# A change to a kernel

A Trainium2 kernel in Tile. Each change is traced through the code before it is run; then its result is given, and at the end why.

## The inputs

From the reference program:

~~~python
D_MODEL = 1024
BATCH = 1
SEQ = 512
DEPTH = 1
POOL_WINDOWS = (2, 4, 8, 16)
POOL_GROUPS = 4
POOL_GROUP_DIM = 128
POOL_WIDTH = POOL_GROUPS * POOL_GROUP_DIM
ATTN_HEADS = 8
ATTN_HEAD_DIM = 128
ATTN_WIDTH = ATTN_HEADS * ATTN_HEAD_DIM
KV_DIM = ATTN_HEAD_DIM
IDX_HEADS = 4
IDX_DIM = 64
TOPK_MAX = 256
Q_BLOCK = 128
N_BUCKETS = 32
MAX_DISTANCE = 128
N_MEM = 256
MEM_HEADS = 4
MEM_HEAD_DIM = 128
MEM_WIDTH = MEM_HEADS * MEM_HEAD_DIM
D_FF = -(-8 * D_MODEL // (3 * 256)) * 256
EPS = 1e-6
IN_SPLITS = (POOL_WIDTH, ATTN_WIDTH, KV_DIM, KV_DIM, IDX_HEADS * IDX_DIM, IDX_DIM, IDX_HEADS, D_MODEL, D_MODEL)
IN_WIDTH = sum(IN_SPLITS)
DEPTH_2 = 2
HEAD_DIM = 64
ATTN_WIDTH_2 = D_MODEL
N_Q_HEADS = ATTN_WIDTH_2 // HEAD_DIM
N_KV_HEADS = N_Q_HEADS // 4
Q_PER_KV = N_Q_HEADS // N_KV_HEADS
KV_WIDTH = N_KV_HEADS * HEAD_DIM
WINDOW = 128
ATTN_BLOCK = 128
D_INNER = D_MODEL
SSM_HEAD_DIM = 64
N_SSM_HEADS = D_INNER // SSM_HEAD_DIM
N_SSM_GROUPS = 2
D_STATE = 128
def setup_inputs(seed=0):
    out = dict(first_inputs(seed))
    for name, value in second_inputs(seed + 1).items():
        if name != "x":
            out[name + "_2"] = value
    return out
def setup_inputs(seed=0):
    import zlib
    import numpy as np
    out = dict(_drawn_inputs(seed))
    spreads = {}
    factors = {'norm_mix_post': 3.158,
     'pool_scale': 2.955,
     'norm_mem_pre': 3.69,
     'norm_mem_post': 3.562,
     'norm_ffn_pre': 3.335,
     'norm_ffn_post': 4.828,
     'conv_b_2': 7.653,
     'd_skip_2': 3.964,
     'ssm_norm_w_2': 24.552,
     'sinks_2': 4.912}
    for name, (base, spread) in spreads.items():
        noise = np.random.default_rng([zlib.crc32(name.encode()), seed]).standard_normal(out[name].shape)
        drawn = base * np.exp(spread * noise) if base else spread * noise
        out[name] = __import__('jax').numpy.asarray(drawn.astype(out[name].dtype))
    for name, factor in factors.items():
        out[name] = (out[name] * factor).astype(out[name].dtype)
    return out
~~~

## The kernel

This version passes the check below. Parts that the changes do not touch are left out, as marked.

~~~python
import math
from contextlib import ExitStack
import numpy as np
import concourse.bass as bass
from concourse import mybir
F32 = mybir.dt.float32
F32R = mybir.dt.float32r
AF = mybir.ActivationFunctionType
ALU = mybir.AluOpType
P = 128
S = 512
D = 1024
KD = D // P
NEG = -1.0e30
D_FF = 2816
KF = D_FF // P
ALPHA = 4.0 ** 0.25
SLOPES = [2.0 ** (-0.5 * h) for h in range(1, 17)]
VEC = {}
def _vec_layout():
    off = 0
    for name, n in (
# ... lines 23 to 32 left out
NVEC = _vec_layout()
TAIL = {"mix": 4, "ffn": 4, "l0": 5, "l1": 3}
class Unit:
    def __init__(self, tiles):
        self.tiles = tiles
    def __getitem__(self, idx):
        c = idx[1]
        o = c.start // S
        return self.tiles[o][:, c.start - o * S : c.stop - o * S]
class Kern:
    SLOTS = {"G": 34, "R": 34, "acc": 2, "sq": 2, "ht": 2, "rs": 2}
    HALVES = (slice(0, 256), slice(256, 512))
    def __init__(self, ctx, tc, aps):
        self.ctx, self.tc, self.nc, self.a = ctx, tc, tc.nc, aps
        pool = lambda name, **kw: ctx.enter_context(tc.tile_pool(name=name, **kw))
        self.cp = pool("const", bufs=1)
        self.wp = pool("wts", bufs=3)
        self.rp = pool("acts", bufs=1)
        self.sp = pool("small", bufs=1)
        self.pp = pool("psum", bufs=1, space=bass.MemoryType.PSUM)
        self.dp = pool("scratch", bufs=1, space=bass.MemoryType.DRAM)
        self.n = 0
        self.head = None
    def nm(self, s):
        self.n += 1
        return f"{s}_{self.n}"
    def f(self, tag, dt=F32):
        return self.rp.tile([P, S], dt, tag=tag, bufs=self.SLOTS[tag], name=self.nm(tag))
    def r(self, tag):
        return self.f(tag, F32R)
    def s(self, tag, shape, bufs=1, dt=F32):
        return self.sp.tile(list(shape), dt, tag=tag, bufs=bufs, name=self.nm(tag))
    def ps(self, tag="mm"):
        return self.pp.tile([P, S], F32, tag=tag, bufs={"mm": 4, "lg": 2, "tr": 2}[tag], name=self.nm("ps" + tag))
    def col(self, name, j):
        off, n = VEC[name]
        return self.vec[:, off + j : off + j + 1]
    def weights(self, src, n=1024):
        nc = self.nc
        raw = self.wp.tile([P, 1024], F32, tag="wraw", bufs=3, name=self.nm("wraw"))
        nc.sync.dma_start(raw[:, :n], src)
        hi = self.wp.tile([P, 1024], F32R, tag="whi", bufs=3, name=self.nm("whi"))
        lo = self.wp.tile([P, 1024], F32R, tag="wlo", bufs=3, name=self.nm("wlo"))
        nc.scalar.copy(hi[:, :n], raw[:, :n])
        nc.vector.tensor_tensor(lo[:, :n], raw[:, :n], hi[:, :n].bitcast(F32), ALU.subtract)
        return hi, lo
    def held(self, src, tag, n=1024):
        nc = self.nc
        raw = self.wp.tile([P, 1024], F32, tag="wraw", bufs=3, name=self.nm("wraw"))
        nc.sync.dma_start(raw[:, :n], src)
        his, los = [], []
        for o in range(0, n, S):
            w = min(S, n - o)
            hi, lo = self.r(tag), self.r(tag)
            self.split(raw[:, o : o + w], hi[:, :w], lo[:, :w])
            his.append(hi)
            los.append(lo)
        return Unit(his), Unit(los)
    def split(self, src, hi, lo, scale=None):
        nc = self.nc
        if scale is None:
            nc.scalar.copy(hi, src)
            nc.vector.tensor_tensor(lo, src, hi.bitcast(F32), ALU.subtract)
        else:
            nc.scalar.activation(hi, src, AF.Copy, scale=scale)
            nc.vector.scalar_tensor_tensor(lo, src, scale, hi.bitcast(F32), ALU.mult, ALU.subtract)
    def pair(self, src, tag, scale=None, w=S):
        hi, lo = self.r(tag), self.r(tag)
        self.split(src[:, :w], hi[:, :w], lo[:, :w], scale)
        return hi, lo
    def mm3(self, out, w, xs, m=P, start=True, stop=True, woff=0):
        nc = self.nc
        whi, wlo = w
        n = len(xs)
        for k, (xh, xl) in enumerate(xs):
            c = slice(woff + k * m, woff + (k + 1) * m)
            nc.tensor.matmul(out, whi[:, c], xh, start=start and k == 0, stop=False)
            nc.tensor.matmul(out, whi[:, c], xl, start=False, stop=False)
        self.begin()
        for k, (xh, xl) in enumerate(xs):
            c = slice(woff + k * m, woff + (k + 1) * m)
            nc.tensor.matmul(out, wlo[:, c], xh, start=False, stop=stop and k == n - 1)
    def begin(self):
        if self.head is not None:
            self.pending, self.head = self.head, None
            self.pump(1)
    def units_by_k(self, units, xs, c, each=lambda k: None):
        nc = self.nc
        outs = []
        for i in range(len(units)):
            if i % 2 == 0:
                bank = self.ps()
            outs.append(bank[:, 256 * (i % 2) : 256 * (i % 2) + 256])
        n = len(xs)
        for k, (xh, xl) in enumerate(xs):
            cc = slice(k * P, (k + 1) * P)
            for i, (o, (whi, wlo)) in enumerate(zip(outs, units)):
                nc.tensor.matmul(o, whi[:, cc], xh[:, c], start=k == 0 and i % 2 == 0, stop=False, skip_group_check=True)
                nc.tensor.matmul(o, whi[:, cc], xl[:, c], start=False, stop=False, skip_group_check=True)
                nc.tensor.matmul(o, wlo[:, cc], xh[:, c], start=False, stop=k == n - 1, skip_group_check=True)
            if k == 1:
                self.begin()
            elif k > 1:
                self.pump(1)
            each(k)
        return outs
    def proj(self, src, xs, n=1024, m=P, cols=slice(0, S), w=None):
        w = w or self.weights(src, n)
        pt = self.ps()
        xs = [(a[:, cols], b[:, cols]) for a, b in xs]
        o = pt[:m, : xs[0][0].shape[1]]
        self.mm3(o, w, xs, m)
        return o
    def sumsq(self, src, acc, first, eng=None):
        nc = self.nc
        if first:
            self.last_sq = nc.scalar.activation(acc, src, AF.Square)
        else:
            t = self.f("sq")[:, : acc.shape[1]]
            self.last_sq = nc.scalar.activation(t, src, AF.Square)
            (eng or nc.gpsimd).tensor_tensor(acc, acc, t, ALU.add)
    def rstd(self, rs, acc, eps, scale=1.0):
        nc = self.nc
        pt = self.ps("tr")[:, : acc.shape[1]]
        nc.tensor.matmul(pt, self.ones, acc, start=True, stop=True)
        self.inv_sqrt(rs, pt, acc, eps, scale)
    def tanh(self, out, src, scale=1.0):
        self.ln_set = False
        self.nc.scalar.activation(out, src, AF.Tanh, scale=scale)
# ... lines 162 to 175 left out
        nc.scalar.activation(rs, rs, AF.Exp, scale=-0.5)
# ... lines 177 to 183 left out
        def half(c):
            for k in range(KD):
                self.sumsq(self.x[k][:, c], acc[:, c], k == 0, nc.vector)
            self.rstd(rs[:, c], acc[:, c], 1e-6)
            yield 1
            for k in range(KD):
                t = self.f("ht")[:, c]
                nc.vector.scalar_tensor_tensor(t, self.x[k][:, c], self.col(gname, k), rs[:, c], ALU.mult, ALU.mult)
                self.split(t, h[k][0][:, c], h[k][1][:, c])
                yield 1
        return half
    def pairs(self, tag, n=KD):
        return [(self.r(tag), self.r(tag)) for _ in range(n)]
    def pre_scale(self, gname, h, rows=False):
        nc = self.nc
        acc = self.f("acc")
        rs = self.s("rt", (P, 4), 2) if rows else self.f("G")
        def each(k, c, x):
            g = self.col(gname, k)
            hi, lo = (t[:, c] for t in h[k])
            nc.scalar.activation(hi, x, AF.Copy, scale=g)
            nc.vector.scalar_tensor_tensor(lo, x, g, hi.bitcast(F32), ALU.mult, ALU.subtract)
            self.sumsq(x, acc[:, c], k == 0, nc.vector)
        def end(c):
            if not rows:
                return self.rstd(rs[:, c], acc[:, c], 1e-6)
            pt = self.ps("tr")[:, :2]
            for i in range(2):
                nc.tensor.matmul(pt[:, i : i + 1], acc[:, c][:, i * P : (i + 1) * P], self.ones[:, :1], start=True, stop=True)
            b = c.start // P
            self.inv_sqrt(rs[:, b : b + 2], pt, self.s("ru", (P, 2), 2), 1e-6)
        return each, end, rs
    def pump(self, n=99):
        for _ in range(n):
            if next(self.pending, None) is None:
                break
    def tail(self, load, mm, use, chain, n, hold=False):
        full = slice(0, S)
        a, b = self.HALVES
        steps = [(j, full) for j in range(KD - n)] + [(j, a) for j in range(KD - n, KD)]
        steps += [(j, b) for j in range(KD - n, KD)]
        ws = {}
# ... lines 226 to 240 left out
    def post_norm(self, gname, eps, otag, src, each, end=None, late=4):
        nc = self.nc
        acc, rs = self.f("acc"), self.f("rs")
        os_ = [self.f(otag) for _ in range(KD)]
        def use(j, c, pt):
            nc.scalar.activation(os_[j][:, c], pt, AF.Copy, scale=self.col(gname, j))
            self.sumsq(pt, acc[:, c], j == 0, nc.vector if j >= late else None)
        def chain(c):
            self.rstd(rs[:, c], acc[:, c], eps)
            yield 1
            for k in range(KD):
                t, x = os_[k][:, c], src(k, c)
                nc.vector.tensor_tensor(t, t, rs[:, c], ALU.mult)
                nc.vector.tensor_tensor(x, x, t, ALU.add)
                each(k, c, x)
                if k < KD - 1:
                    yield 1
            if end is not None:
                end(c)
            yield 1
        return use, chain
    def load_x(self):
        xs = []
        for k in range(KD):
            t = self.f("G")
            self.nc.sync.dma_start(t, self.a["xT"][k])
            xs.append(t)
        return xs
    def load(self, name, shape, eng=None, tag=None):
        t = self.cp.tile(list(shape), F32, tag=tag or name, name=name)
        (eng or self.nc.scalar).dma_start(t, self.a[name])
        return t
    def consts(self):
        nc, a = self.nc, self.a
        self.ln_set = True
        nc.scalar.preload_act_table_set("natural_log_exp_and_others")
        self.vec = self.load("vecs", [P, NVEC])
        self.ones = self.cp.tile([P, P], F32, tag="ones", name="ones")
        nc.vector.memset(self.ones, 1.0 / D)
        self.epst = {}
        for i, v in enumerate((1e-6, 4e-6, 1e-5, 4e-5)):
            t = self.cp.tile([P, 1], F32, tag=f"eps{i}", name=f"eps{i}")
            nc.vector.memset(t, v)
            self.epst[v] = t
    def consts2(self):
        eng = self.nc.sync
        self.ident = self.load("ident", [P, P], eng)
        self.cmask = self.load("cmask", [P, P], eng)
        self.invc = self.load("invc", [P, 64], eng)
    def bias_tables(self):
        nc, a = self.nc, self.a
        tab = self.load("table", [32, 8])
        self.v1 = self.dp.tile([8, 640], F32, tag="t1", name="t1")
        self.tv = self.dp.tile([8, P, 640], F32, tag="ts", name="ts")
# ... lines 295 to 302 left out
    def bias_rows(self, i):
        rows = slice(32 * i, 32 * i + 32)
        dst = self.tv[:, rows, :].rearrange("h p c -> p h c")
        self.nc.sync.dma_start(dst, self.v1[:, :].unsqueeze(0).broadcast_to([32, 8, 640]))
    def toeplitz(self, h):
        t = self.f("G")
        sap = self.tv[:, :, :]
        self.nc.scalar.dma_start(t, bass.AP(tensor=sap.tensor, offset=sap.offset + 127 + 640 * P * h, ap=[[639, P], [1, S]]))
        return t
    def topk_scores(self, i, qi, ki, wtok):
        nc = self.nc
        N = (i + 1) * P
# ... lines 315 to 331 left out
    def topk_mask(self, score):
        nc = self.nc
        N = score.shape[1]
# ... lines 335 to 354 left out
    def softmax_rows(self, pt, pr):
        nc = self.nc
        st = self.s("st", (P, 4), 8)
        mx, nm, sm, rc = (st[:, j : j + 1] for j in range(4))
        nc.vector.tensor_tensor_reduce(pr, pt, pr, 1.0, -3.0e38, ALU.add, ALU.max, mx)
        nc.vector.tensor_scalar(nm, mx, -1.0, None, ALU.mult)
        nc.scalar.activation(pr, pr, AF.Exp, bias=nm, accum_out=sm)
        nc.vector.reciprocal(rc, sm)
        nc.vector.tensor_scalar(pr, pr, rc, None, ALU.mult)
    def mixer(self):
        nc, a = self.nc, self.a
        h = self.h
        W = iter(range(32))
        unit = lambda: self.proj(a["w_in"][next(W)], h)
        first = [(self.ps(), 68, self.weights(a["w_idx"], 8 * 68))]
# ... lines 370 to 379 left out
        pt = first[0][0]
        kh, kl = self.r("R"), self.r("R")
# ... lines 382 to 397 left out
        def pool_out(g):
            pt = self.ps()
            self.mm3(pt, pwt, [pooled[g]], woff=g * P)
            t = self.f("ht")
            nc.scalar.activation(t, pt, AF.Copy, scale=self.col("pool_scale", g))
            mixed.append(self.pair(t, "R"))
# ... lines 404 to 427 left out
        pt = unit()
# ... lines 429 to 449 left out
        def logits(hd):
            tb = self.toeplitz(hd)
            prs = {}
            qh, ql = qs[hd]
            for blocks in ((2,), (0, 1), (3,)):
                bank, pts, o = self.ps("lg"), [], 0
                for i in blocks:
                    N = (i + 1) * P
                    pt = bank[:, o : o + N]
                    q = slice(i * P, N)
                    for n, (l, r) in enumerate(((qh, k[0]), (qh, k[1]), (ql, k[0]))):
                        nc.tensor.matmul(pt, l[:, q], r[:, :N], start=n == 0, stop=n == 2)
                    pts.append(pt)
                    o += N
                for i, pt in zip(blocks, pts):
                    pr = self.f("G")[:, : pt.shape[1]]
                    nc.gpsimd.tensor_tensor(pr, tb[:, 384 - P * i :], self.cmask if i == 0 else masks[i], ALU.add)
                    self.softmax_rows(pt, pr)
                    prs[i] = pr
            return prs
        def transposed(prs):
            pts = {}
            for kts in ((0,), (1, 3), (2,)):
                ptt = self.ps("tr")
                w = 0
                for kt in kts:
                    for i in range(kt, 4):
                        nc.tensor.transpose(ptt[:, w : w + P], prs[i][:, kt * P : (kt + 1) * P], self.ident)
                        w += P
                th, tl = self.pair(ptt, "G", w=w)
                w = 0
                for kt in kts:
                    n = S - kt * P
                    pts[kt] = th[:, w : w + n], tl[:, w : w + n]
                    w += n
            return pts
        def values(pts):
            pos = self.ps("mm")
            for kt in range(4):
                th, tl = pts[kt]
                ks = slice(kt * P, (kt + 1) * P)
                o = pos[:, kt * P :]
                nc.tensor.matmul(o, v[0][:, ks], th, start=kt == 0, stop=False, skip_group_check=True)
                nc.tensor.matmul(o, v[0][:, ks], tl, start=False, stop=False, skip_group_check=True)
                nc.tensor.matmul(o, v[1][:, ks], th, start=False, stop=kt == 3, skip_group_check=True)
            return self.pair(pos, "R")
        att, prs = [], None
        for hd in range(9):
# ... lines 498 to 517 left out
        def load(j):
            w = self.weights(a["w_out"][j]) if j < KD - TAIL["mix"] else self.held(a["w_out"][j], "GR"[j % 2])
            if j == 7:
                self.x = self.load_x()
            return w
        use, chain = self.post_norm("norm_mix_post", 4e-6, "R", lambda k, c: self.x[k][:, c], each, end, late=5)
        self.tail(load, lambda j, w, c: self.proj(None, merged, cols=c, w=w), use, chain, TAIL["mix"], True)
    def mem_kv(self):
        nc, a = self.nc, self.a
        self.spill = self.dp.tile([8, P, S], F32, tag="spill", name="spill")
        acc, rs = self.f("acc")[:, :256], self.f("rs")[:, :256]
        ms, pks = [], []
        def load_mem(j):
            t = self.f("R")
            nc.sync.dma_start(t, a["memT"][j])
            ms.extend((t[:, :256], t[:, 256:]))
        def square(k):
            t = self.f("R")[:, :256]
            nc.gpsimd.tensor_tensor(t if k else acc, ms[k], ms[k], ALU.mult)
            if k:
                nc.gpsimd.tensor_tensor(acc, acc, t, ALU.add)
        def raw(src):
            t = self.wp.tile([P, 1024], F32, tag="wraw", bufs=3, name=self.nm("wraw"))
            nc.sync.dma_start(t, src)
            return t
        A, B = self.HALVES
# ... lines 544 to 579 left out
        def key(j):
            t = self.f("ht")[:, :256]
            nc.vector.scalar_tensor_tensor(t, pks[j], P ** -0.5, rs, ALU.mult, ALU.mult)
            k = self.r("R")
            self.split(t, k[:, :256], k[:, 256:])
            nc.scalar.dma_start(self.spill[j], k.bitcast(F32))
# ... lines 586 to 604 left out
    def memory(self):
        nc, a = self.nc, self.a
        h, rs = self.h, self.rs
        A, B = self.HALVES
        q, att = self.pairs("G", 4), self.pairs("R", 4)
        ws = [self.weights(a["w_q_mem"][j]) for j in range(3)]
# ... lines 611 to 616 left out
        def queries(c, each=lambda k: None):
            for j, pt in enumerate(self.units_by_k(ws, h, c, each)):
                self.split(pt, q[j][0][:, c], q[j][1][:, c])
        def logits(hd, c):
            kh, kl = mk[hd]
            qh, ql = q[hd]
            bank = self.ps("lg")
            for i in range(2):
                qq = slice(c.start + i * P, c.start + i * P + P)
                for n, (l, r) in enumerate(((qh, kh), (qh, kl), (ql, kh))):
                    nc.tensor.matmul(bank[:, 256 * i : 256 * i + 256], l[:, qq], r[:, :256], start=n == 0, stop=n == 2)
            st = self.s("st4", (P, 20), 2)
            mx, nm, sm, rc = (st[:, 2 * i : 2 * i + 2] for i in range(4))
            pr = self.f("R")
            nc.vector.tensor_reduce(mx, bank.rearrange("p (b k) -> p b k", b=2), mybir.AxisListType.X, ALU.max)
            r = rs[:, c.start // P : c.start // P + 2]
            nc.vector.scalar_tensor_tensor(nm, mx, -1.0, r, ALU.mult, ALU.mult)
            parts = [pr[:, 256 * i : 256 * i + 256] for i in range(2)]
            for i, p in enumerate(parts):
                nc.scalar.activation(p, bank[:, 256 * i : 256 * i + 256], AF.Exp, bias=nm[:, i : i + 1], scale=r[:, i : i + 1], accum_out=sm[:, i : i + 1])
            nc.vector.reciprocal(rc, sm)
            for i, p in enumerate(parts):
                (nc.vector if i else nc.gpsimd).tensor_scalar(p, p, rc[:, i : i + 1], 1.0, ALU.mult, ALU.mult)
            return parts
        def values(hd, c, prs):
            ptt = self.ps("tr")
            for kt in range(2):
                for i in range(2):
                    nc.tensor.transpose(ptt[:, (2 * kt + i) * P : (2 * kt + i + 1) * P], prs[i][:, kt * P : (kt + 1) * P], self.ident)
            th, tl = self.r("ht"), self.r("sq")
            self.split(ptt, th, tl)
            pos = self.ps("mm")[:, :256]
            for kt in range(2):
                k = slice(256 * kt, 256 * kt + 256)
                vh, vl = (t[:, hd * P : (hd + 1) * P] for t in mv[kt])
                nc.tensor.matmul(pos, vh, th[:, k], start=kt == 0, stop=False)
                nc.tensor.matmul(pos, vh, tl[:, k], start=False, stop=False)
                nc.tensor.matmul(pos, vl, th[:, k], start=False, stop=kt == 1)
            self.split(pos, att[hd][0][:, c], att[hd][1][:, c])
        self.h = self.pairs("G")
        scale, end, self.rs = self.pre_scale("norm_ffn_pre", self.h)
        self.xd = self.dp.tile([KD, P, S], F32, tag="xd", name="xd")
        def each(k, c, x):
            scale(k, c, x)
            nc.scalar.dma_start(self.xd[k][:, c], x)
        def out(j, c):
            o = self.ps()[:, :256]
            self.mm3(o, wo[j // 2], [(x[:, c], y[:, c]) for x, y in att], woff=512 * (j % 2))
            use(j, c, o)
        use, chain = self.post_norm("norm_mem_post", 1e-6, "R", lambda k, c: self.x[k][:, c], each, end)
        queries(A)
        pa, pb = [logits(j, A) for j in range(4)], []
        self.pump()
        for i in range(4, 8):
            nc.sync.dma_start(kv[i].bitcast(F32), self.spill[i])
        wo = [self.held(a["w_o_mem"][0], "G")]
        queries(B, lambda k: values(k // 2, A, pa[k // 2]) if k % 2 else None)
        wo += [self.weights(a["w_o_mem"][1]), self.weights(a["w_o_mem"][2])]
        for j in range(8):
            if j == 4:
                wo.append(self.weights(a["w_o_mem"][3]))
            out(j, A)
            if j < 4:
                pb.append(logits(j, B))
        for j in range(4):
            values(j, B, pb[j])
            if j == 0:
                self.head = chain(A)
                self.begin()
        for j in range(8):
            self.pump(1)
# ... lines 688 to 690 left out
    def ffn(self):
# ... lines 692 to 694 left out
        def gate(fb, c, g, pg=None):
            pg = self.proj(a["w_gate"][fb], h) if pg is None else pg
            nc.vector.tensor_tensor(g, pg, self.rs[:, c], ALU.mult)
            t = self.f("sq")[:, c]
            self.tanh(t, g, scale=0.5)
            nc.vector.scalar_tensor_tensor(g, t, 1.0, g, ALU.add, ALU.mult)
        def up(fb, c, g, pu=None):
            pu = self.proj(a["w_up"][fb], h) if pu is None else pu
            y = self.f("sq")[:, c]
            nc.vector.tensor_tensor(y, pu, self.rs[:, c], ALU.mult)
            nc.vector.tensor_tensor(y, y, g, ALU.mult)
            self.split(y, hid[fb][0][:, c], hid[fb][1][:, c], 0.5)
        full = slice(0, S)
        hid += self.pairs("R", 2)
        g = [self.f("ht") for _ in range(2)]
        first = [self.weights(z) for z in (a["w_gate"][0], a["w_up"][0], a["w_gate"][1])]
        first.append(self.held(a["w_up"][1], "R"))
        for c in self.HALVES:
            for i, pt in enumerate(self.units_by_k(first, h, c)):
                (up if i % 2 else gate)(i // 2, c, g[i // 2][:, c], pt)
            self.pump()
        for fb in range(2, KF):
            hid += self.pairs("R" if fb < 17 else "G", 1)
            g = self.f("ht")
            gate(fb, full, g)
            up(fb, full, g)
        def load(j):
            return [self.weights(a["w_down"][j][:, c * P : min(c + 8, KF) * P], min(8, KF - c) * P) for c in (0, 8, 16)]
        def mm(j, w, cols):
            pt = self.ps()[:, : cols.stop - cols.start]
            for i, c in enumerate((0, 8, 16)):
                self.mm3(pt, w[i], [(x[:, cols], y[:, cols]) for x, y in hid[c : c + 8]], start=i == 0, stop=i == 2)
            return pt
        def src(k, c):
            t = self.s("w256", (P, 256), 9)
            nc.scalar.dma_start(t, self.xd[k][:, c])
            return t
        self.h = self.pairs("G")
        use, chain = self.post_norm("norm_ffn_post", 1e-6, "G", src,
                                    lambda k, c, t: self.split(t, self.h[k][0][:, c], self.h[k][1][:, c]))
        self.tail(load, mm, use, chain, TAIL["ffn"])
    def l2_consts(self):
        nc, a = self.nc, self.a
        self.tril = self.load("tril", [P, P], nc.sync, "cmask")
        self.dist = self.load("dist", [P, 256], nc.sync)
        self.sinks = self.load("sinks", [P, 32], nc.sync)
        self.small = self.load("small16", [16, 4], nc.sync)
        sel = self.load("sel", [48, 16], nc.sync)
        self.sel = self.cp.tile([48, 16], F32R, tag="selr", name="selr")
        nc.vector.tensor_copy(self.sel, sel)
    def hybrid(self, L):
        nc, a = self.nc, self.a
        W = a["w_in2"][L]
# ... lines 748 to 751 left out
        cw0, _ = VEC[f"conv_w{L}"]
        cwh = self.s("cwh", (P, 60))
        nc.vector.tensor_scalar(cwh, self.vec[:, cw0 : cw0 + 60], 0.5, None, ALU.mult)
        def conv(j, tag):
            y, o = self.f("ht"), self.f(tag)
            cw = lambda w: cwh[:, w * 12 + j : w * 12 + j + 1]
            pt = self.proj(W[4 + j], h)
            nc.scalar.activation(y, pt, AF.Identity, scale=cw(3), bias=cwh[:, 48 + j : 49 + j])
            for s in (1, 2, 3):
                nc.vector.scalar_tensor_tensor(y[:, s:], pt[:, : S - s], cw(3 - s), y[:, s:], ALU.mult, ALU.add)
            th = self.f("sq")
            self.tanh(th, y)
            nc.vector.scalar_tensor_tensor(o, th, 1.0, y, ALU.add, ALU.mult)
            return o
        def silu(t, pz):
            self.tanh(t, pz, scale=0.5)
            nc.vector.scalar_tensor_tensor(t, t, 1.0, pz, ALU.add, ALU.mult)
# ... lines 769 to 774 left out
        first = [self.weights(W[24 + j]) for j in range(3)]
        first.append(self.held(W[27], "R"))
        zs = [self.f("R") for _ in range(4)]
# ... lines 778 to 781 left out
        pt = self.ps("lg")[:48]
# ... lines 783 to 787 left out
        BC = [conv(8 + j, "R") for j in range(4)]
        nc.scalar.activation(e, xr, AF.Abs)
        nc.scalar.activation(e, e, AF.Exp, scale=-1.0)
# ... lines 791 to 803 left out
        nc.vector.memset(ahl.bitcast(F32), 0.0)
        self.split(acs, ahl[0:16, :], ahl[32:48, :])
        B, C = BC[:2], BC[2:]
        ptd = self.ps("tr")
        for c in range(4):
            cc = slice(c * P, (c + 1) * P)
            nc.tensor.transpose(ptd[:, c * 16 : c * 16 + 16], dtf[:, cc], self.ident[:16, :16])
            nc.tensor.transpose(ptd[:, 64 + c * 16 : 80 + c * 16], acs[:, cc], self.ident[:16, :16])
        dtt = self.s("dtt", (P, 128))
        nc.vector.tensor_copy(dtt, ptd[:, :128])
        dtok, atok = dtt[:, :64], dtt[:, 64:]
        pl = self.ps("tr")
        nc.tensor.matmul(pl[:, :64], self.ident[:, P - 1 :].broadcast_to([P, P]), atok, start=True, stop=True)
        cdec = self.s("cdec", (P, 64))
        nc.scalar.activation(cdec, pl[:, :64], AF.Exp)
        dend = self.s("dend", (P, 64))
        nc.vector.tensor_tensor(dend, pl[:, :64], atok, ALU.subtract)
        nc.scalar.activation(dend, dend, AF.Exp)
        nc.vector.tensor_tensor(dend, dend, dtok, ALU.mult)
        xs = [conv(0, "G"), conv(1, "G")]
        cb = []
        for g in range(2):
            pt = self.ps("lg")
            for c in range(4):
                cc = slice(c * P, (c + 1) * P)
                nc.tensor.matmul(pt[:, cc], B[g][:, cc], C[g][:, cc], start=True, stop=True)
            t = self.f("R")
            t3, p3 = (z.rearrange("p (c l) -> p c l", l=P) for z in (t, pt))
# ... lines 832 to 848 left out
        def tokens(g):
            for c in range(4):
                cc = slice(c * P, (c + 1) * P)
                ptx = self.ps("tr")
                for j in range(4):
                    nc.tensor.transpose(ptx[:, j * P : (j + 1) * P], xs[4 * g + j][:, cc], self.ident)
                xdt[g, c] = self.f("G")
                o = c * 16 + 8 * g
                nc.vector.tensor_tensor(d3(xdt[g, c]), d3(ptx), bc(dtok, o), ALU.mult)
                if c == 3:
                    break
                xe = self.f("ht")
                nc.vector.tensor_tensor(d3(xe), d3(ptx), bc(dend, o), ALU.mult)
                pst = self.ps("lg")
                nc.tensor.matmul(pst, bt[c][:, g * P : (g + 1) * P], xe, start=True, stop=True)
                prev = self.f("R")
                if c == 0:
                    nc.scalar.copy(prev, pst)
                else:
                    nc.vector.tensor_tensor(d3(prev), d3(prevs[g, c - 1]), bc(cdec, o), ALU.mult)
                    nc.vector.tensor_tensor(prev, prev, pst, ALU.add)
                prevs[g, c] = prev
        for j in range(2, 4):
            xs.append(conv(j, "G"))
        xs.append(conv(4, "G"))
        tokens(0)
        def decay(j):
            ee = self.f("R")
            dfs = []
            for e_ in range(2):
                hd = 2 * j + e_
                pb = self.ps("lg")
                nc.tensor.matmul(pb, self.sel[:, hd : hd + 1].broadcast_to([48, P]), ahl, start=True, stop=True)
                df = self.f("R")
                for c in range(4):
                    cc = slice(c * P, (c + 1) * P)
                    nc.scalar.activation(df[:, cc], pb[:, cc], AF.Relu, bias=atok[:, c * 16 + hd : c * 16 + hd + 1], scale=-1.0)
                rows = slice(64 * e_, 64 * e_ + 64)
                nc.scalar.activation(ee[rows, P:], pb[rows, P:], AF.Exp)
                nc.scalar.activation(df, df, AF.Exp, scale=-1.0)
                (nc.vector if e_ else nc.gpsimd).tensor_tensor(df, df, cb[hd // 8], ALU.mult)
                dfs.append(df)
            return dfs, ee
        def heads(j, ws, ee):
            g = j // 4
            pyd = self.ps("tr")
            for c in range(4):
                cc = slice(c * P, (c + 1) * P)
                for e_ in range(2):
                    hd = (2 * j + e_) % 8
                    nc.tensor.matmul(pyd[64 * e_ : 64 * e_ + 64, cc], xdt[g, c][:, hd * 64 : hd * 64 + 64], ws[e_][:, cc],
                                     start=c == 0, stop=c == 3, skip_group_check=True)
            pyo = self.ps("tr")
            for c in range(1, 4):
                cc = slice(c * P, (c + 1) * P)
                o = (j % 4) * P
                nc.tensor.matmul(pyo[:, cc], prevs[g, c - 1][:, o : o + P], C[g][:, cc], start=c == 1, stop=c == 3, skip_group_check=True)
            y = xs[j]
            nc.vector.scalar_tensor_tensor(y, y, self.col(f"d_skip{L}", j), pyd, ALU.mult, ALU.add)
            nc.vector.tensor_tensor(ee[:, P:], ee[:, P:], pyo[:, P:], ALU.mult)
            nc.vector.tensor_tensor(y[:, P:], y[:, P:], ee[:, P:], ALU.add)
        def gated_norm(g, acc):
            rs = self.f("rs")
            self.rstd(rs, acc, 4e-5, 2.0)
            for i in range(4 * g, 4 * g + 4):
                t = self.f("ht")
                nc.vector.scalar_tensor_tensor(t, xs[i], self.col(f"ssm_norm{L}", i), rs, ALU.mult, ALU.mult)
                cat[8 + i] = self.pair(t, "R")
        cat = [None] * 16
        accs = []
        ws = decay(0)
        for j in range(8):
            g = j // 4
            if j < 3:
                xs.append(conv(5 + j, "G"))
            elif j < 7:
                zs.append(self.f("R"))
                silu(zs[-1], self.proj(W[25 + j], h))
            nxt = decay(j + 1) if j < 7 else None
            if j == 3:
                tokens(1)
            heads(j, *ws)
            ws = nxt
            y = xs[j]
            nc.vector.tensor_tensor(y, y, zs[j], ALU.mult)
            if j == 6:
                gated_norm(0, accs[0])
            if j % 4 == 0:
                accs.append(self.f("acc"))
            self.sumsq(y, accs[-1], j % 4 == 0)
        top, bot = slice(0, 64), slice(64, P)
        kt = []
        for j in range(2):
            pt = self.proj(W[j], h)
            ks = [[self.r("G") for _ in range(2)] for _ in range(2)]
            for (kh, kl), r, o in zip(ks, (top, bot), (bot, top)):
                self.split(pt[r], kh[r], kl[r], 0.125)
                for t in (kh, kl):
                    nc.gpsimd.tensor_copy(t[o], t[r].bitcast(F32))
            kt.append(ks)
        vs = [self.f("G") for _ in range(2)]
        pv = [self.ps("mm") for _ in range(2)]
        for c in range(2):
            wh, wl = self.weights(W[2 + c])
            for t in range(4):
                o = pv[t // 2][:, 256 * (t % 2) : 256 * (t % 2) + 256]
                tt = slice(t * P, (t + 1) * P)
                for kk in range(4):
                    k = 4 * c + kk
                    ws = slice(256 * kk, 256 * kk + 256)
                    st = k == 0 and t % 2 == 0
                    nc.tensor.matmul(o, h[k][0][:, tt], wh[:, ws], start=st, stop=False, skip_group_check=True)
                    nc.tensor.matmul(o, h[k][0][:, tt], wl[:, ws], start=False, stop=False, skip_group_check=True)
                    nc.tensor.matmul(o, h[k][1][:, tt], wh[:, ws], start=False, stop=k == 7, skip_group_check=True)
        for v, pt in zip(vs, pv):
            nc.scalar.copy(v, pt)
        gated_norm(1, accs[1])
        def scores(t, q):
            j, e_ = divmod(t, 2)
            kh, kl = kt[j // 4][e_]
            head = (2 * (j // 4) + e_) * 4 + j % 4
            sink = self.sinks[:, 16 * L + head : 16 * L + head + 1]
            al = self.s("w256", (P, 256), 9)
            nc.gpsimd.tensor_scalar(al, self.dist, -SLOPES[head], 1.0, ALU.mult, ALU.mult)
            st = self.s("st4", (P, 20), 2)
            mx, nm, sm, rc, es = (st[:, 4 * i : 4 * i + 4] for i in range(5))
            pts, prs = [], []
            for b in range(4):
                qq = slice(b * P, (b + 1) * P)
                lo_ = max(0, b - 1) * P
                n = (b + 1) * P - lo_
                kk = slice(lo_, lo_ + n)
                if b % 2 == 0:
                    bank = self.ps("lg")
                pt = bank[:, 256 * (b % 2) : 256 * (b % 2) + n]
                nc.tensor.matmul(pt, q[e_][:, qq], kh[:, kk], start=True, stop=False)
                nc.tensor.matmul(pt, q[e_][:, qq], kl[:, kk], start=False, stop=True)
                pts.append(pt)
            for b, pt in enumerate(pts):
                n = pt.shape[1]
                pr = self.s("w256", (P, 256), 9)[:, :n]
                nc.vector.tensor_tensor_reduce(pr, pt, al[:, 256 - n :], 1.0, sink, ALU.add, ALU.max, mx[:, b : b + 1])
                prs.append(pr)
            nc.vector.tensor_scalar(nm, mx, -1.0, None, ALU.mult)
            for b in range(4):
                nc.scalar.activation(prs[b], prs[b], AF.Exp, bias=nm[:, b : b + 1], accum_out=sm[:, b : b + 1])
            nc.scalar.activation(es, nm, AF.Exp, bias=sink)
            nc.vector.tensor_tensor(sm, sm, es, ALU.add)
            nc.vector.reciprocal(rc, sm)
            for b in range(4):
                (nc.gpsimd if b % 2 else nc.vector).tensor_scalar(prs[b], prs[b], rc[:, b : b + 1], 1.0, ALU.mult, ALU.mult)
            return prs
        def transposed(prs):
            pts = []
            for half in range(2):
                ptt = self.ps("tr")
                w = 0
                for kb in (2 * half, 2 * half + 1):
                    for b in (kb, kb + 1):
                        if b > 3:
                            continue
                        src = prs[b][:, P:] if (b == kb and b > 0) else prs[b][:, :P]
                        nc.tensor.transpose(ptt[:, w : w + P], src, self.ident)
                        w += P
                pt = self.f("sq" if half else "ht")[:, :w]
                nc.scalar.copy(pt, ptt[:, :w])
                pts.append(pt)
            return pts
        def values(j, pts):
            pos = self.ps("mm")
            for kb in range(4):
                for e_ in range(2):
                    pt = pts[e_][kb // 2]
                    pt = pt[:, 256 * (kb % 2) : min(256 * (kb % 2) + 256, pt.shape[1])]
                    c = 256 * (kb % 2) + 64 * (2 * (j // 4) + e_)
                    nc.tensor.matmul(pos[64 * e_ : 64 * e_ + 64, kb * P : kb * P + pt.shape[1]], vs[kb // 2][:, c : c + 64], pt,
                                     start=kb == 0, stop=kb == 3, skip_group_check=True)
            return pos
        def queries(j):
            pt = self.proj(W[16 + j], h)
            qs = [self.r("G") for _ in range(2)]
            for t, r, o in zip(qs, (top, bot), (bot, top)):
                self.split(pt[r], t[r], t[o])
            return qs
        q = queries(0)
        gate, pts = {}, {}
        prs = None
        for t in range(17):
            j, e_ = divmod(t, 2)
            nxt = scores(t, q) if t < 16 else None
            if t:
                pts[t - 1] = transposed(prs)
            if e_ == 1:
                pz = self.proj(W[32 + j], h)
                g = gate[j] = self.f("R")
                self.tanh(g, pz, scale=0.5)
                nc.vector.scalar_tensor_tensor(g, g, 1.0, pz, ALU.add, ALU.mult)
                if j < 7:
                    q = qn
            elif j < 7:
                qn = queries(j + 1)
            if e_ == 0 and t:
                i = j - 1
                pos = values(i, (pts[2 * i], pts[2 * i + 1]))
                nc.vector.tensor_tensor(gate[i], gate[i], pos, ALU.mult)
                cat[i] = self.pair(gate[i], "R", 0.5)
            prs = nxt
        order = list(range(8, 16)) + list(range(8))
        acc, acc2, rs = self.f("acc"), self.f("acc"), self.f("rs")
        vs = [self.f("G") for _ in range(KD)]
        if L == 0:
            self.h = self.pairs("G")
        def load(j):
            return [self.weights(a["w_out2"][L][j][:, i * 1024 : i * 1024 + 1024]) for i in range(2)]
        def mm(j, w, c):
            pt = self.ps()[:, : c.stop - c.start]
            for i in range(2):
                xs_ = [(cat[q][0][:, c], cat[q][1][:, c]) for q in order[8 * i : 8 * i + 8]]
                self.mm3(pt, w[i], xs_, start=i == 0, stop=i == 1)
            return pt
        def use(j, c, pt):
            v = vs[j][:, c]
            nc.vector.scalar_tensor_tensor(v, h[j][0][:, c].bitcast(F32), ALPHA, pt, ALU.mult, ALU.add)
            nc.vector.scalar_tensor_tensor(v, h[j][1][:, c].bitcast(F32), ALPHA, v, ALU.mult, ALU.add)
            eng = nc.vector if j >= KD - 1 - L else nc.gpsimd
            if j == 0:
                eng.tensor_copy(acc[:, c], v)
            else:
                eng.tensor_tensor(acc[:, c], acc[:, c], v, ALU.add)
            self.sumsq(v, acc2[:, c], j == 0, eng)
# ... lines 1079 to 1127 left out
def _units(w):
    K, M = w.shape
    return np.ascontiguousarray(
        w.reshape(K // P, P, M // P, P).transpose(2, 1, 0, 3).reshape(M // P, P, K))
def _rows(w, n):
    K, M = w.shape
    return np.ascontiguousarray(
        w.reshape(K // P // n, n, P, M).transpose(0, 2, 1, 3).reshape(K // P // n, P, n * M))
# ... lines 1136 to 1161 left out
def layout(inp):
    A = {k: np.asarray(v) for k, v in inp.items()}
# ... lines 1164 to 1188 left out
        q, k, v, za, zs, xbc, dt = np.split(w, np.cumsum([1024, 256, 256, 1024, 1024, 1536]), axis=1)
        w2.append(np.concatenate([_units(k), _rows(v, 4), _units(xbc), _units(q[:, perm]), _units(zs), _units(za[:, perm])]))
        wdt.append(_rows(dt, KD)[0])
        wo = A["w_out_2"][l]
# ... lines 1193 to 1209 left out
def kernel(**inputs):
# ... lines 1211 to 1215 left out
    aps = {n: nc.dram_tensor(n, a.shape, mybir.dt.from_np(a.dtype), kind="ExternalInput").ap() for n, a in arrays.items()}
    aps["out"] = nc.dram_tensor("out", (KD, P, S), F32, kind="ExternalOutput").ap()
# ... lines 1218 to 1223 left out
~~~

## The check

Each version is built for the chip and then run in the instruction-level simulator with its race detector on. The run must end, and the outputs must be finite and agree with the reference within bounds. A version can fail by a data race, a semaphore race, a deadlock, NaN or inf, wrong values, a read of memory that it has not written, or a refusal by the build. The simulator fills memory that was never written with NaN and refuses most reads of bytes that still belong to an earlier tile. Tile gives a tile its slot at its first write; tiles of one tag take their slots in the order in which the code first writes them, while other ready work may be reordered; a deadlock over slots is found when the kernel is built.

## Change 1, to the kernel above

~~~diff
--- before.py
+++ after.py
@@ -53,6 +53,7 @@
         self.dp = pool("scratch", bufs=1, space=bass.MemoryType.DRAM)
         self.n = 0
         self.head = None
+        self.piece = 2 * S
     def nm(self, s):
         self.n += 1
         return f"{s}_{self.n}"
@@ -74,7 +75,9 @@
         hi = self.wp.tile([P, 1024], F32R, tag="whi", bufs=3, name=self.nm("whi"))
         lo = self.wp.tile([P, 1024], F32R, tag="wlo", bufs=3, name=self.nm("wlo"))
         nc.scalar.copy(hi[:, :n], raw[:, :n])
-        nc.vector.tensor_tensor(lo[:, :n], raw[:, :n], hi[:, :n].bitcast(F32), ALU.subtract)
+        for o in range(0, n, self.piece):
+            c = slice(o, min(o + self.piece, n))
+            nc.vector.tensor_tensor(lo[:, c], raw[:, c], hi[:, c].bitcast(F32), ALU.subtract)
         return hi, lo
     def held(self, src, tag, n=1024):
         nc = self.nc
@@ -636,7 +639,7 @@
                 nc.scalar.activation(p, bank[:, 256 * i : 256 * i + 256], AF.Exp, bias=nm[:, i : i + 1], scale=r[:, i : i + 1], accum_out=sm[:, i : i + 1])
             nc.vector.reciprocal(rc, sm)
             for i, p in enumerate(parts):
-                (nc.vector if i else nc.gpsimd).tensor_scalar(p, p, rc[:, i : i + 1], 1.0, ALU.mult, ALU.mult)
+                nc.vector.tensor_scalar(p, p, rc[:, i : i + 1], 1.0, ALU.mult, ALU.mult)
             return parts
         def values(hd, c, prs):
             ptt = self.ps("tr")
@@ -658,7 +661,7 @@
         self.xd = self.dp.tile([KD, P, S], F32, tag="xd", name="xd")
         def each(k, c, x):
             scale(k, c, x)
-            nc.scalar.dma_start(self.xd[k][:, c], x)
+            nc.sync.dma_start(self.xd[k][:, c], x)
         def out(j, c):
             o = self.ps()[:, :256]
             self.mm3(o, wo[j // 2], [(x[:, c], y[:, c]) for x, y in att], woff=512 * (j % 2))
@@ -671,13 +674,12 @@
             nc.sync.dma_start(kv[i].bitcast(F32), self.spill[i])
         wo = [self.held(a["w_o_mem"][0], "G")]
         queries(B, lambda k: values(k // 2, A, pa[k // 2]) if k % 2 else None)
-        wo += [self.weights(a["w_o_mem"][1]), self.weights(a["w_o_mem"][2])]
+        wo += [self.held(a["w_o_mem"][j], "R") for j in (1, 2, 3)]
         for j in range(8):
-            if j == 4:
-                wo.append(self.weights(a["w_o_mem"][3]))
             out(j, A)
             if j < 4:
                 pb.append(logits(j, B))
+        self.ahead = [self.weights(z) for z in (a["w_gate"][0], a["w_up"][0], a["w_gate"][1])]
         for j in range(4):
             values(j, B, pb[j])
             if j == 0:
@@ -707,8 +709,7 @@
         full = slice(0, S)
         hid += self.pairs("R", 2)
         g = [self.f("ht") for _ in range(2)]
-        first = [self.weights(z) for z in (a["w_gate"][0], a["w_up"][0], a["w_gate"][1])]
-        first.append(self.held(a["w_up"][1], "R"))
+        first = self.ahead + [self.held(a["w_up"][1], "R")]
         for c in self.HALVES:
             for i, pt in enumerate(self.units_by_k(first, h, c)):
                 (up if i % 2 else gate)(i // 2, c, g[i // 2][:, c], pt)
@@ -727,7 +728,7 @@
             return pt
         def src(k, c):
             t = self.s("w256", (P, 256), 9)
-            nc.scalar.dma_start(t, self.xd[k][:, c])
+            nc.sync.dma_start(t, self.xd[k][:, c])
             return t
         self.h = self.pairs("G")
         use, chain = self.post_norm("norm_ffn_post", 1e-6, "G", src,
@@ -872,6 +873,8 @@
             xs.append(conv(j, "G"))
         xs.append(conv(4, "G"))
         tokens(0)
+        for j in range(5, 7):
+            xs.append(conv(j, "G"))
         def decay(j):
             ee = self.f("R")
             dfs = []
@@ -882,11 +885,15 @@
                 df = self.f("R")
                 for c in range(4):
                     cc = slice(c * P, (c + 1) * P)
-                    nc.scalar.activation(df[:, cc], pb[:, cc], AF.Relu, bias=atok[:, c * 16 + hd : c * 16 + hd + 1], scale=-1.0)
+                    at = atok[:, c * 16 + hd : c * 16 + hd + 1]
+                    if e_:
+                        nc.scalar.activation(df[:, cc], pb[:, cc], AF.Relu, bias=at, scale=-1.0)
+                    else:
+                        nc.vector.tensor_scalar(df[:, cc], pb[:, cc], at, 0.0, ALU.subtract, ALU.min)
                 rows = slice(64 * e_, 64 * e_ + 64)
                 nc.scalar.activation(ee[rows, P:], pb[rows, P:], AF.Exp)
-                nc.scalar.activation(df, df, AF.Exp, scale=-1.0)
-                (nc.vector if e_ else nc.gpsimd).tensor_tensor(df, df, cb[hd // 8], ALU.mult)
+                nc.scalar.activation(df, df, AF.Exp, scale=-1.0 if e_ else 1.0)
+                nc.vector.tensor_tensor(df, df, cb[hd // 8], ALU.mult)
                 dfs.append(df)
             return dfs, ee
         def heads(j, ws, ee):
@@ -914,16 +921,48 @@
                 t = self.f("ht")
                 nc.vector.scalar_tensor_tensor(t, xs[i], self.col(f"ssm_norm{L}", i), rs, ALU.mult, ALU.mult)
                 cat[8 + i] = self.pair(t, "R")
+        top, bot = slice(0, 64), slice(64, P)
+        kt = []
+        def keys(j):
+            pt = self.proj(W[j], h)
+            ks = [[self.r("G") for _ in range(2)] for _ in range(2)]
+            for (kh, kl), r, o in zip(ks, (top, bot), (bot, top)):
+                self.split(pt[r], kh[r], kl[r], 0.125)
+                for t in (kh, kl):
+                    nc.sync.dma_start(t[o].bitcast(F32), t[r].bitcast(F32))
+            return ks
+        def token_values():
+            vs = [self.f("G") for _ in range(2)]
+            pv = [self.ps("mm") for _ in range(2)]
+            for c in range(2):
+                wh, wl = self.weights(W[2 + c])
+                for t in range(4):
+                    o = pv[t // 2][:, 256 * (t % 2) : 256 * (t % 2) + 256]
+                    tt = slice(t * P, (t + 1) * P)
+                    for kk in range(4):
+                        k = 4 * c + kk
+                        ws = slice(256 * kk, 256 * kk + 256)
+                        st = k == 0 and t % 2 == 0
+                        nc.tensor.matmul(o, h[k][0][:, tt], wh[:, ws], start=st, stop=False, skip_group_check=True)
+                        nc.tensor.matmul(o, h[k][0][:, tt], wl[:, ws], start=False, stop=False, skip_group_check=True)
+                        nc.tensor.matmul(o, h[k][1][:, tt], wh[:, ws], start=False, stop=k == 7, skip_group_check=True)
+            for v, pt in zip(vs, pv):
+                nc.scalar.copy(v, pt)
+            return vs
         cat = [None] * 16
         accs = []
         ws = decay(0)
         for j in range(8):
             g = j // 4
-            if j < 3:
-                xs.append(conv(5 + j, "G"))
-            elif j < 7:
+            if j == 0:
+                xs.append(conv(7, "G"))
+            elif j < 5:
                 zs.append(self.f("R"))
-                silu(zs[-1], self.proj(W[25 + j], h))
+                silu(zs[-1], self.proj(W[27 + j], h))
+            elif j == 5:
+                vs = token_values()
+            else:
+                kt.append(keys(j - 6))
             nxt = decay(j + 1) if j < 7 else None
             if j == 3:
                 tokens(1)
@@ -936,32 +975,6 @@
             if j % 4 == 0:
                 accs.append(self.f("acc"))
             self.sumsq(y, accs[-1], j % 4 == 0)
-        top, bot = slice(0, 64), slice(64, P)
-        kt = []
-        for j in range(2):
-            pt = self.proj(W[j], h)
-            ks = [[self.r("G") for _ in range(2)] for _ in range(2)]
-            for (kh, kl), r, o in zip(ks, (top, bot), (bot, top)):
-                self.split(pt[r], kh[r], kl[r], 0.125)
-                for t in (kh, kl):
-                    nc.gpsimd.tensor_copy(t[o], t[r].bitcast(F32))
-            kt.append(ks)
-        vs = [self.f("G") for _ in range(2)]
-        pv = [self.ps("mm") for _ in range(2)]
-        for c in range(2):
-            wh, wl = self.weights(W[2 + c])
-            for t in range(4):
-                o = pv[t // 2][:, 256 * (t % 2) : 256 * (t % 2) + 256]
-                tt = slice(t * P, (t + 1) * P)
-                for kk in range(4):
-                    k = 4 * c + kk
-                    ws = slice(256 * kk, 256 * kk + 256)
-                    st = k == 0 and t % 2 == 0
-                    nc.tensor.matmul(o, h[k][0][:, tt], wh[:, ws], start=st, stop=False, skip_group_check=True)
-                    nc.tensor.matmul(o, h[k][0][:, tt], wl[:, ws], start=False, stop=False, skip_group_check=True)
-                    nc.tensor.matmul(o, h[k][1][:, tt], wh[:, ws], start=False, stop=k == 7, skip_group_check=True)
-        for v, pt in zip(vs, pv):
-            nc.scalar.copy(v, pt)
         gated_norm(1, accs[1])
         def scores(t, q):
             j, e_ = divmod(t, 2)
@@ -996,7 +1009,7 @@
             nc.vector.tensor_tensor(sm, sm, es, ALU.add)
             nc.vector.reciprocal(rc, sm)
             for b in range(4):
-                (nc.gpsimd if b % 2 else nc.vector).tensor_scalar(prs[b], prs[b], rc[:, b : b + 1], 1.0, ALU.mult, ALU.mult)
+                nc.vector.tensor_scalar(prs[b], prs[b], rc[:, b : b + 1], 1.0, ALU.mult, ALU.mult)
             return prs
         def transposed(prs):
             pts = []
@@ -1030,6 +1043,7 @@
             for t, r, o in zip(qs, (top, bot), (bot, top)):
                 self.split(pt[r], t[r], t[o])
             return qs
+        self.piece = S
         q = queries(0)
         gate, pts = {}, {}
         prs = None
@@ -1053,6 +1067,7 @@
                 nc.vector.tensor_tensor(gate[i], gate[i], pos, ALU.mult)
                 cat[i] = self.pair(gate[i], "R", 0.5)
             prs = nxt
+        self.piece = 2 * S
         order = list(range(8, 16)) + list(range(8))
         acc, acc2, rs = self.f("acc"), self.f("acc"), self.f("rs")
         vs = [self.f("G") for _ in range(KD)]
~~~

### Trace

**Step 1. Hunks in order.**
- `__init__`: new `self.piece = 2 * S`.
- `weights`: the `lo` subtraction is cut into pieces (tags `wraw`, `whi`, `wlo`).
- Memory `logits`: the row scale goes all to Vector.
- Memory `each`: the `xd` store moves from the scalar to the sync queue.
- `wo[1..3]` become `held(..., "R")`: 3 × 4 tiles of tag R. `self.ahead` takes three `weights` sets early.
- `ffn`: `first` comes from `self.ahead`; the `xd` load moves to sync.
- `hybrid`: conv 5 and 6 run before `decay`; even heads use a Vector subtract/min; the `cb` multiply goes to Vector.
- `keys` and `token_values` move into the head loop at j = 6, 7 and j = 5; the half copy becomes a DMA; `silu` moves to j = 1..4.
- Attention row scale goes to Vector; `piece` is S during attention.

**Step 2. The pieces.** With `piece` 1024 and n = 1024, 544 or 768, `range(0, n, 1024)` gives one trip, slice 0:n, as before. With 512, n = 1024 gives 0:512 and 512:1024, and `min(o + self.piece, n)` covers any remainder. All of `lo[:, :n]` is written before a matmul reads it.

**Step 3. Decay arithmetic.** Old: relu(at − pb), then exp(−·). New, for `e_ == 0`: `tensor_scalar(df, pb, at, 0.0, ALU.subtract, ALU.min)` gives min(pb − at, 0) = −relu(at − pb), then `scale=1.0`. The values are equal. One tensor input is in PSUM (`pb`), and the pointer `at` is fp32 in SBUF (`dtt`), which is legal for Vector. Scalar also reads the `pb` bank in `ee[rows, P:]`. The Trainium skill's PSUM page makes even read-with-read by two engines in one bank × quadrant a collision; Tile serializes same-bank accesses of two engines within a tensor, so these two are ordered.

**Step 4. Convs and gates.** Is every index still there in time? `xs` gets conv 0–4, then 5 and 6, then 7 at j = 0: eight in order. `tokens(1)` at j = 3 reads `xs[4..7]`, all present. Old `silu` used `W[25+j]` for j = 3..6, so 28..31; new uses `W[27+j]` for j = 1..4, again 28..31. At j = 4, `zs[4]` was appended at j = 1; at j = 7, `zs[7]` at j = 4.

**Step 5. Names.** `vs` inside `token_values` is local and returned; `values` reads the outer `vs`, bound at j = 5 and rebound only after the attention loop. The helper's `ws` is local too, so the loop's `ws` (the decay pair) is not overwritten. `kt` receives `keys(0)` and `keys(1)`, and `scores` reads `kt[j // 4]` afterwards. `top` and `bot` are defined before the loop.

**Step 6. The key DMA.** `nc.sync.dma_start(t[o].bitcast(F32), t[r].bitcast(F32))` moves 64 partitions from one half of a tile to the other, with disjoint bytes and equal dtypes, so there is no cast on a hardware queue. `split` writes `t[r]` first, Tile orders the DMA after it, and the matmuls on `kh[:, kk]` after the DMA. The existing `nc.sync.dma_start(kv[i].bitcast(F32), self.spill[i])` shows the same F32 view of a DMA destination.

**Step 7. G slots (34) in the head loop.** h holds 16.
- Before `decay(0)`, `bt` (tag not printed) apart: xs 7 + xdt 4 + 16 = 27; j = 0 makes it 28.
- j = 3, `tokens(1)`: 16 + 8 + 8 = 32; after `heads(3)`, 28.
- j = 5, `vs`: 30.
- j = 6, `keys(0)`: 34, before `gated_norm(0)` frees xs 0..3. This is exactly full; afterwards 30.
- j = 7, `keys(1)`: 34 again. `heads(7)` then frees xdt, and `gated_norm(1)` frees four xs.
- `queries(0)` begins at 26, so two query sets fit.

Does a left-out tile of tag G stay live here? `ahl` is read up to `decay(7)`, after `keys(0)`. Its tag is not printed. Its [48, S] form and the `dt` argument of `s`, which no printed call uses, suggest the small pool. One more G tile would give 35 and a stuck build; this stays open.

**Step 8. R slots (34) in the head loop.** At j = 3: C 2, cb 2, prevs 6, zs 5 at most, decay 6, that is 21, and a few more if `bt` is R. At j = 6, with the eight `cat` tiles: about 21. There is room.

**Step 9. The held output weights.** `Unit.__getitem__` needs a slice inside one 512-column tile. `woff=512 * (j % 2)` with k = 0..3 spans 0:512 or 512:1024, so each slice stays in one tile. All four `wo` entries exist before `out(0, A)`.

R live at `out(7, A)`: att 8, `os_` 8, pb 4, held 12 = 32. The old h and `kv` remain. The passing code writes `held(..., "G")` before `queries(B)`, with x 8 and q 8 in G; 16 more for h would make 36, so h is likely not all G. If h is all R, `kv` may be in G, in whole or in part. After `queries(B)` h is free. With `kv` in G the peak of 32 fits. With only the key half in R, j = 3 gives 8 + 4 + 4 + 12 + 4 = 32 as well. Four value tiles in R would make 36 at j = 7. The declaration of `kv` is left out, so this is not decided.

**Step 10. The early FFN weights.** `self.ahead` fills all three `whi`/`wlo` slots before `chain(A)`. The printed code between there and `first` calls no other `weights`; the held `w_up[1]` takes only `wraw` and R. The old `ws` for the queries end with `queries(B)`. A few lines at the end of `memory` are left out; with all `wo` held they have no evident need of a set.

**Step 11. Queue moves.** Is the `xd` read in `src` still after the store? Both name the DRAM tile `self.xd`, so Tile puts a wait between them; being on one queue would not be enough, since the Trainium skill's DMA page gives no completion order there. Each new wait on sync follows code order, so no cycle appears.

**Step 12. Remaining Vector moves.** The `tensor_scalar` calls keep an SBUF pointer scalar and an immediate; the `cb` multiply has two SBUF inputs, both starting at partition 0. All are legal.

**Step 13. Weighing.** Values, indices, ordering and operand rules close. The riskiest accesses are the first writes of `keys(0)` at 34 of 34 G slots and the twelve R tiles of `wo`; the count in step 7 closes the first as far as printed, and step 9 fits the likeliest placement of `kv`. If either fails, it would be a slot deadlock at build. The forecast is a pass.

Verdict before the run: it passes the check (chance of passing: 76 in 100).

### Result

The version passed the check. It also gave the right result on a Trainium2 chip.

## Why change 1 passed

A near version produced NaN or inf:

~~~text
NonfiniteError: dt.float32@pslg_1646_8683_set:[[512, 128], [1, 128]]_acted has 4119 nonfinite elements, 25.140380859375%
~~~

From that version to this one:

~~~diff
--- before.py
+++ after.py
@@ -814,6 +814,4 @@
         nc.vector.tensor_copy(dtt, ptd[:, :128])
         dtok, atok = dtt[:, :64], dtt[:, 64:]
-        ntok = self.s("ntok", (P, 64))
-        nc.vector.tensor_scalar(ntok, ptd[:, 64:128], -1.0, None, ALU.mult)
         pl = self.ps("tr")
         nc.tensor.matmul(pl[:, :64], self.ident[:, P - 1 :].broadcast_to([P, P]), atok, start=True, stop=True)
@@ -888,8 +886,13 @@
                 for c in range(4):
                     cc = slice(c * P, (c + 1) * P)
-                    nc.scalar.activation(df[:, cc], pb[:, cc], AF.Exp, bias=ntok[:, c * 16 + hd : c * 16 + hd + 1])
+                    at = atok[:, c * 16 + hd : c * 16 + hd + 1]
+                    if e_:
+                        nc.scalar.activation(df[:, cc], pb[:, cc], AF.Relu, bias=at, scale=-1.0)
+                    else:
+                        nc.vector.tensor_scalar(df[:, cc], pb[:, cc], at, 0.0, ALU.subtract, ALU.min)
                 rows = slice(64 * e_, 64 * e_ + 64)
                 nc.scalar.activation(ee[rows, P:], pb[rows, P:], AF.Exp)
-                nc.vector.scalar_tensor_tensor(df, df, 1.0, cb[hd // 8], ALU.min, ALU.mult)
+                nc.scalar.activation(df, df, AF.Exp, scale=-1.0 if e_ else 1.0)
+                nc.vector.tensor_tensor(df, df, cb[hd // 8], ALU.mult)
                 dfs.append(df)
             return dfs, ee
~~~

The place most likely to break is the even-head branch of `decay`, where the clamp moved from Scalar to Vector. The line `nc.vector.tensor_scalar(df[:, cc], pb[:, cc], at, 0.0, ALU.subtract, ALU.min)` bounds the exponent at 0 before `nc.scalar.activation(df, df, AF.Exp, scale=-1.0 if e_ else 1.0)`. Odd heads keep Relu and a scale of -1.0. Both exponents are at most 0, so Exp gives at most 1.

The near version ran `AF.Exp` directly on `pb[:, cc]` with bias `ntok[...]` and clamped afterwards with `ALU.min` against 1.0. The message names a `pslg` tile, the pattern `[[512, 128], [1, 128]]` and the suffix `_acted`. That fits this Exp over one 128 by 128 block: 4119 of 16384 elements is 25.14 percent. Likely those are the entries where the key token lies after the query token, the difference is large and positive, and Exp overflows; the lines building `acs` are left out.

The deciding rule comes from the message: an activation result must itself be finite, so a later `ALU.min` does not repair it for this check. Whether the chip's minimum would have made the near version's final values harmless is not run.

The trace in hindsight. The forecast was right. One claim in it is not supported: step 7 says that a 35th G tile means a stuck build, and step 13 repeats this as a slot deadlock. A tile without a slot waits, and here `decay(7)` and `gated_norm(0)`, whose ends free slots, do not need the key tile that would wait and write no new G tile. Step 3 decided it: it shows min(pb − at, 0) = −relu(at − pb) ahead of Exp. It did not name overflow as what the order of clamp and Exp prevents. The recounts hold: 34 G tiles at `keys(0)` and again at `keys(1)`, 26 before `queries(0)`, 32 R tiles at `out(7, A)`. Steps 7 to 10 rested partly on left-out lines or a guess: the tag of `ahl`, the tag of `bt`, the placement of `kv`, the end of `memory`. The pass settles that no slot deadlock arises there, without showing which tag each of those tiles has.

To carry over. When a clamp around an exponential is rewritten or moved to another engine, check that it still bounds the argument before the Exp; a minimum taken afterwards leaves a nonfinite intermediate that this check refuses.
